# A change to a kernel

A Trainium2 kernel in raw Bass. Each change is traced through the code before it is run; then its result is given, and at the end why.

## The inputs

From the reference program:

~~~python
D_MODEL = 1024
BATCH = 1
SEQ = 1024
DEPTH = 1
DEC_BATCH = 8
DEC_SEQ = 4
PAST_LEN = 4096
PAGE_SIZE = 128
HEAD_DIM = 64
ATT_WIDTH = D_MODEL // 2
N_HEADS_A = ATT_WIDTH // HEAD_DIM
N_IDX_HEADS = 8
D_IDX = 64
IDX_ROPE = 32
ROPE_BASE = 10000.0
TOPK_MAX = 256
Q_BLOCK = 128
NUM_BUCKETS = 32
MAX_DISTANCE = 128
SSM_WIDTH = D_MODEL // 2
SSM_HEAD_DIM = 64
SSM_HEADS = SSM_WIDTH // SSM_HEAD_DIM
SSM_GROUPS = 2
D_STATE = 128
CONV_W = 4
CONV_CH = SSM_WIDTH + 2 * SSM_GROUPS * D_STATE
CHUNK = 128
MIX_WIDTH = ATT_WIDTH + SSM_WIDTH
EPS = 1e-6
SPLIT_WIDTHS = (ATT_WIDTH, ATT_WIDTH, ATT_WIDTH, ATT_WIDTH, N_IDX_HEADS * D_IDX, D_IDX, N_IDX_HEADS, SSM_WIDTH, CONV_CH, SSM_HEADS)
IN_COLS = sum(SPLIT_WIDTHS)
kernel_name = "hymba_dsa_ssd_sandwich_step"
_drawn_inputs = setup_inputs
def setup_inputs(seed: int = 0) -> dict:
    key = jax.random.key(seed)
    ks = jax.random.split(key, 20)
    f32 = jnp.float32
    n_pages = PAST_LEN // PAGE_SIZE
    n_pool = (5 * DEC_BATCH * n_pages + 3) // 4
    def nrm(k, shape, s):
        return jax.random.normal(k, shape, f32) * s
    dt0 = jnp.exp(jax.random.uniform(ks[12], (DEPTH, SSM_HEADS), f32, math.log(1e-3), math.log(1e-1)))
    return {
        "x_prompt": nrm(ks[0], (BATCH, SEQ, D_MODEL), 1.0),
        "x_sample": nrm(ks[1], (DEC_BATCH, DEC_SEQ, D_MODEL), 1.0),
        "cache_k": nrm(ks[2], (DEPTH, n_pool, PAGE_SIZE, N_HEADS_A, HEAD_DIM), 1.0),
        "cache_v": nrm(ks[3], (DEPTH, n_pool, PAGE_SIZE, N_HEADS_A, HEAD_DIM), 1.0),
        "cache_kidx": nrm(ks[4], (DEPTH, n_pool, PAGE_SIZE, D_IDX), 1.0),
        "state_ssm": nrm(ks[5], (DEPTH, DEC_BATCH, SSM_HEADS, SSM_HEAD_DIM, D_STATE), 0.5),
        "state_conv": nrm(ks[6], (DEPTH, DEC_BATCH, CONV_W - 1, CONV_CH), 1.0),
        "page_table": jax.random.permutation(ks[7], n_pool)[:DEC_BATCH * n_pages].reshape(DEC_BATCH, n_pages).astype(jnp.int32),
        "g_pre": 1.0 + nrm(ks[8], (DEPTH, D_MODEL), 0.05),
        "w_in": nrm(ks[9], (DEPTH, D_MODEL, IN_COLS), D_MODEL ** -0.5),
        "conv_w": nrm(ks[10], (DEPTH, CONV_W, CONV_CH), CONV_W ** -0.5),
        "conv_b": nrm(ks[11], (DEPTH, CONV_CH), 0.02),
        "dt_bias": dt0 + jnp.log(-jnp.expm1(-dt0)),
        "a_log": jnp.log(jax.random.uniform(ks[13], (DEPTH, SSM_HEADS), f32, 1.0, 16.0)),
        "d_skip": 1.0 + nrm(ks[14], (DEPTH, SSM_HEADS), 0.1),
        "g_ssm": 1.0 + nrm(ks[15], (DEPTH, SSM_WIDTH), 0.05),
        "w_out": nrm(ks[16], (DEPTH, MIX_WIDTH, D_MODEL), MIX_WIDTH ** -0.5),
        "g_post": 1.0 + nrm(ks[17], (DEPTH, D_MODEL), 0.05),
        "rel_bias": nrm(ks[18], (NUM_BUCKETS, N_HEADS_A), 0.5),
    }
def setup_inputs(seed=0):
    import zlib
    import numpy as np
    out = dict(_drawn_inputs(seed))
    spreads = {}
    factors = {}
    for name, (base, spread) in spreads.items():
        noise = np.random.default_rng([zlib.crc32(name.encode()), seed]).standard_normal(out[name].shape)
        drawn = base * np.exp(spread * noise) if base else spread * noise
        out[name] = __import__('jax').numpy.asarray(drawn.astype(out[name].dtype))
    for name, factor in factors.items():
        out[name] = (out[name] * factor).astype(out[name].dtype)
    return out
~~~

## The kernel

This version passes the check below. Parts that the changes do not touch are left out, as marked.

~~~python
from contextlib import ExitStack
import numpy as np
import concourse.bass as bass
from concourse import mybir
F32 = mybir.dt.float32
F16 = mybir.dt.float16
U32 = mybir.dt.uint32
I32 = mybir.dt.int32
ALU = mybir.AluOpType
ACT = mybir.ActivationFunctionType
X_AXIS = mybir.AxisListType.X
P = 128
# ... lines 13 to 15 left out
NS = BD * TD
# ... lines 17 to 19 left out
NPAGE = PAST // PAGE
H, DH = 8, 64
# ... lines 22 to 40 left out
def shape_constants():
# ... lines 42 to 82 left out
    c["iota"] = np.tile(np.arange(256, dtype=f)[None], (P, 1))
# ... lines 84 to 93 left out
def build(nc, i, o):
# ... lines 95 to 104 left out
    wis = nc.dram_tensor("wi_sample", [NS, H], F32, kind="Internal").ap()
    V = nc.vector
    with ExitStack() as ctx:
        def sb(name, shape, dt=F32):
            return ctx.enter_context(nc.sbuf_tensor(name, shape, dt))
        def sem(name):
            return nc.alloc_semaphore(name=name)
# ... lines 112 to 114 left out
        XB = sb("XB", [P, 9 * 1024])
        R2 = sb("R2", [P, 8192])
        QIT = sb("QIT", [P, 4, SEQ])
        KIT = sb("KIT", [P, ROWS])
        SC = sb("scores", [P, offs[NT]])
        WK = sb("WK", [P, 4096])
        ident = sb("ident_sb", [P, P])
        upto = sb("upto_sb", [P, P])
        after = sb("after_sb", [P, P])
# ... lines 124 to 127 left out
        iota = sb("iota_sb", [P, 256])
# ... lines 129 to 146 left out
        slot31 = sb("slot31", [P, NS])
        nm33 = sb("nm33", [NS, NS + 1])
        qblk = sb("qblk", [P, 4, NS, 2])
        kTs = sb("kTs", [P, 4, NS])
# ... lines 151 to 158 stand in the diff
        dtf = sb("dtf", [P, NT + 1, H])
        Adt = sb("Adt", [P, NT + 1, H])
        ps = ctx.enter_context(nc.psum_tensor("ps", [P, 8, 512], F32))
# ... lines 162 to 202 left out
        newmask, npast = nm33[:, 0:NS], nm33[:, NS:NS + 1]
        hTf = hT[:, :, :].rearrange("p k r -> p (k r)")
# ... lines 205 to 211 stand in the diff
        gate = XB[:, 4096:8192].rearrange("p (t n) -> p t n", t=NT)
        near = WK[:, 0:2048].rearrange("p (h k) -> p h k", h=H)
# ... lines 214 to 219 stand in the diff
        strip = [XB[:, 8192 + 248 * n:8440 + 248 * n] for n in range(4)]
        own = QITf[:, 1536:2048]
# ... lines 222 to 224 left out
        SMx = QITf[:, 2304:2880].rearrange("p (g s) -> p g s", g=2)
        Pback = QITf[:, 2880:3392]
        Pnew = QITf[0:NS, 3392:3648]
# ... lines 228 to 254 left out
        YG = SC[:, :].rearrange("p (t n) -> p t n", t=NT + 1)
# ... lines 256 to 276 left out
        before = nc.snapshot_sems()
# ... lines 278 to 356 left out
        BLOCKS = list(range(FIRST_SEL, NT))
        UNITS = [(n, h) for n in BLOCKS for h in range(H)]
# ... lines 359 to 379 stand in the diff
                engine.wait_ge(s_probs_T, PFILLS[v] + f + 1)
                if 4 * f > n:
                    if n:
# ... lines 383 to 389 stand in the diff
        with nc.Block() as block:
            @block.sync
            def _(sp):
                loads = [(ident, i["ident"]), (upto, i["upto"]), (after, i["after"]), (negdiag, i["negdiag"]),
                         (small, i["small"]), (wselmask, i["wselmask"].rearrange("p (g q) -> p g q", g=2)),
                         (iota, i["iota"]), (iotap, i["iotap"]),
# ... lines 396 to 398 left out
                         (relc[:, 0:TD, :], i["rel_bias"][0:TD].rearrange("(o b) h -> o b h", o=1).to_broadcast([NS, TD, H])),
                         (relc[:, TD:TD + 1, :], i["rel_bias"][NB - 1:NB].rearrange("(o b) h -> o b h", o=1).to_broadcast([NS, 1, H])),
                         (grow, i["g_pre"].to_broadcast([P, D_MODEL]))]
                for dst, src in loads:
                    dst = dst if isinstance(dst, bass.AP) else dst[tuple(slice(None) for _ in src.shape)]
                    sp.dma_start(dst, src).then_inc(s_const, 16)
                for g in range(2):
                    src = i["page_table"][4 * g:4 * g + 4, :].rearrange("b (n o) -> (b n) o", o=1)
                    sp.dma_start(ptab[:, g:g + 1], src).then_inc(s_const, 16)
                for t in range(NT + 1):
                    src = i["x_prompt"][0, t * P:(t + 1) * P, :] if t < NT else i["x_sample"].rearrange("b t d -> (b t) d")
                    sp.dma_start(xt[0:rows(t), t, :], src).then_inc(s_x[t], 16)
# ... lines 411 to 414 left out
                sp.dma_start(ptI[:, :], i["page_table"].rearrange("(o b) n -> o (b n)", o=1).to_broadcast([P, BD * NPAGE])).then_inc(s_table_in, 16)
# ... lines 416 to 421 left out
                for g in range(2):
                    src = wis[g * 16:(g + 1) * 16, :].rearrange("r (h o) -> (r h) o", o=1)
                    sp.dma_start(wif[:, g:g + 1], src).then_inc(s_wi_in, 16)
# ... lines 425 to 502 left out
            def _(pe):
# ... lines 504 to 553 left out
                for u, (n, h) in enumerate(UNITS):
                    if u >= 4:
                        pe.wait_ge(s_relu, u - 3)
                    pair, L = 2 * (u % 4), (n + 1) * P
# ... lines 558 to 580 left out
                for u in range(4):
# ... lines 582 to 584 left out
                    for n in range(4 * u, 4 * u + 4):
                        _, par, tc = SUNITS[n]
# ... lines 587 to 687 left out
            def _(act):
                act.wait_ge(s_ini, 1)
                for t in range(NT + 1):
# ... lines 691 to 694 left out
                    nc.scalar.activation(relu[t % 2][0:m, :], xt[0:m, t, :], ACT.Square,
                                         accum_out=ss[0:m, t:t + 1]).then_inc(s_sq, 1)
# ... lines 697 to 703 left out
                def idx_evac(t):
# ... lines 705 to 709 left out
                    else:
                        for par in range(2):
                            rws = slice(DH * par, DH * par + DH)
                            nc.scalar.copy(QITSh[par][rws].rearrange("p b (t h) -> p h b t", h=H),
                                           ps[rws, 4 + t % 2, 0:H * m].rearrange("p (h b t) -> p h b t", h=H, b=BD)).then_inc(s_idx_T_out, 1)
                    for par in range(2):
                        rws = slice(DH * par, DH * par + DH)
# ... lines 717 to 734 left out
                for u, (n, h) in enumerate(UNITS):
                    L, pair = (n + 1) * P, 2 * (u % 4)
# ... lines 737 to 739 left out
                    src = ps[:, pair:pair + 2, :].rearrange("p a b -> p (a b)")[:, 0:L]
# ... lines 741 to 760 left out
                with act.Fori(0, 2) as j:
                    for half in range(2):
                        for t in range(NT + 1):
# ... lines 764 to 767 left out
                            if t < NT:
                                act.wait_ge(s_mid, j * 16 + half * 8 + t + 1)
                                nc.scalar.activation(sjunk, SS, ACT.Sign, bias=nmid[0:NS, 6:7],
                                                     accum_out=cnt[0:NS, 6:7]).then_inc(s_signs, 1)
# ... lines 772 to 808 left out
            def _(dve):
                V.memset(stat[:, :], 1.0).then_inc(s_ini, 1)
                V.memset(bis[:, :, :], 1.0).then_inc(s_ini, 1)
                for par, (k_rows, q_rows) in enumerate(zip(KITh, QITSh)):
                    rws = slice(DH * (1 - par), DH * (1 - par) + DH)
# ... lines 814 to 876 left out
                for u, (n, h) in enumerate(UNITS):
                    L = (n + 1) * P
# ... lines 879 to 895 left out
                for u in range(4):
# ... lines 897 to 902 left out
                    for n in range(4 * u, 4 * u + 4):
                        _, par, tc = SUNITS[n]
                        a = 64 * (u % 2) + 32 * tc + par
                        dst = SS[:, 0:PAST].rearrange("q (g s) -> q s g", g=NPAGE)[:, a:a + 31:2, :]
                        src = ps[0:NS, 6 + n % 2, :].rearrange("q (s g) -> q s g", g=NPAGE)
# ... lines 908 to 927 left out
                with dve.Fori(0, 2) as j:
                    for q in range(16):
# ... lines 930 to 936 left out
                        for k, n in enumerate(BLOCKS):
                            L = (n + 1) * P
# ... lines 939 to 987 left out
                def page_digits(g):
# ... lines 989 to 991 left out
                    for dst, digit in ((OA[g % 4], slota), (OB[g % 4], slotb)):
                        V.tensor_tensor(dst, digit[:, g, :].rearrange("p (q c) -> p q c", c=1).to_broadcast([P, NS, 16]), i16, ALU.is_equal).then_inc(s_hot, 1)
# ... lines 994 to 1007 left out
                for ct in range(8):
# ... lines 1009 to 1012 left out
                    if ct < len(BLOCKS):
                        k, n = ct, BLOCKS[ct]
                        L = (n + 1) * P
# ... lines 1016 to 1020 left out
                V.tensor_tensor(RWS, ps[:, 5:7, :].rearrange("p a (g q x) -> p (a g) q x", g=2, q=8),
                                iotap[:, 1:9].rearrange("p (g q x) -> p g q x", g=1, x=1).to_broadcast([P, 4, 8, 32]), ALU.mult).then_inc(s_own_digits, 1)
# ... lines 1023 to 1034 left out
        s_far_mask = sem("s_far_mask")
        s_near = sem("s_near")
# ... lines 1037 to 1043 stand in the diff
        s_gate_silu = sem("s_gate_silu")
        s_mask_bias = sem("s_mask_bias")
        s_qk = sem("s_qk")
# ... lines 1047 to 1053 stand in the diff
        s_pv = sem("s_pv")
        s_att = sem("s_att")
# ... lines 1056 to 1058 left out
        s_last_hot = sem("s_last_hot")
# ... lines 1060 to 1065 left out
        s_slot_bias = sem("s_slot_bias")
# ... lines 1067 to 1069 left out
        s_sample_max = sem("s_sample_max")
        s_sample_exp = sem("s_sample_exp")
        s_sample_inverse = sem("s_sample_inverse")
        s_sample_normed = sem("s_sample_normed")
        s_back_T = sem("s_back_T")
        s_back_out = sem("s_back_out")
# ... lines 1076 to 1145 left out
        with nc.Block() as block:
            @block.sync
            def _(sp):
# ... lines 1149 to 1161 left out
                done = 0
# ... lines 1163 to 1187 left out
                sp.dma_start(zt[1], i["g_ssm"].to_broadcast([P, 512])).then_inc(s_g_ssm, 16)
                sp.dma_start(gpost, i["g_post"].to_broadcast([P, D_MODEL])).then_inc(s_g_post, 16)
                ys = o["y_sample"].rearrange("b t d -> (b t) d")
                def load_x(t):
                    src = i["x_prompt"][0, t * P:(t + 1) * P, :] if t < NT else i["x_sample"].rearrange("b t d -> (b t) d")
                    sp.dma_start(xres[t % 4][0:rows(t), :], src).then_inc(s_x_in[t % 4], 16)
# ... lines 1194 to 1216 left out
            def _(pool):
# ... lines 1218 to 1225 left out
                pool.wait_ge(s_near_out, 2)
                for u, (n, h) in enumerate(AUNITS):
# ... lines 1228 to 1234 stand in the diff
                    nc.gpsimd.tensor_tensor(MB[par][:, fw:L], SC[:, offs[n] + fw:offs[n] + L],
                                            near[:, h, 2 * P - nw:2 * P], ALU.add).then_inc(s_mask_bias, 1)
                    for tile in range(NG + 2 * (u - 2), NG + 2 * (u - 1)) if 2 <= u < NS + 2 else ():
                        gather(tile)
                    if u >= AT_NEW + 2:
                        for tile in range(2 * NS + NG + 2 * (u - AT_NEW - 2), 2 * NS + NG + 2 * (u - AT_NEW - 1)):
                            gather(tile)
                for tile in range(2 * NS + NG + 2 * (NA - AT_NEW - 2), 4 * NS):
                    gather(tile)
                pool.wait_ge(s_dt_in, 48)
                for n in range(NT):
# ... lines 1246 to 1248 left out
                    nc.gpsimd.tensor_tensor(dskx[n % 2].rearrange("p (h d) -> p h d", h=H), xN[n % 2].rearrange("p (h d) -> p h d", h=H),
                                            drow[:, 2, :].rearrange("p (h o) -> p h o", o=1).to_broadcast([P, H, DH]), ALU.mult).then_inc(s_skip, 1)
            @block.tensor
            def _(pe):
                pe.wait_ge(s_near, 32)
                for a in range(4):
                    ins = pe.matmul(ps[:, a, :], flip, R2[:, 512 * a:512 * a + 512], start=True, stop=True)
# ... lines 1256 to 1267 stand in the diff
                        ins = pe.transpose(ps[:, 7, (4 * a + c) * NS:(4 * a + c + 1) * NS], src[:, c * P:(c + 1) * P], ident[0:NS, 0:NS])
                ins.then_inc(s_sample_T, 1)
# ... lines 1270 to 1275 left out
                for grp in range(2):
                    pe.transpose(ps[:, 5, 256 + NS * grp:256 + NS * grp + NS], Lnew[:, grp * P:(grp + 1) * P], ident[0:NS, 0:NS])
                for grp in range(2):
                    a, _ = small_at("rep")
                    ins = pe.matmul(ps[:, 5, 320 + 64 * grp:320 + 64 * grp + NS + 1], small[:, a + grp * P:a + (grp + 1) * P], nm33[:, :],
# ... lines 1281 to 1286 left out
                    ins = pe.matmul(ps[0:NS, 6, 192 + H * n:192 + H * n + H], sm(name), Adt[0:NS, NT, :], start=True, stop=True)
                ins.then_inc(s_decay_sums, 1)
# ... lines 1289 to 1328 stand in the diff
                        col = (half * NS + q) * H
                        ins = pe.matmul(ps[:, 7, col:col + H], OHn[q % 2][:, half * P:(half + 1) * P], pbias[:, H * (q % TD):H * (q % TD) + H],
                                        start=True, stop=True)
                    ins.then_inc(s_slot_bias, 1)
                def new_values(grp):
                    if grp:
                        pe.wait_ge(s_own, 1)
                    pe.matmul(ps[:, 7, :], Pnew[:, grp * P:(grp + 1) * P], vs_nat, start=True, stop=False, skip_group_check=True)
# ... lines 1337 to 1346 left out
                def sample_part(step):
                    if step < NS:
                        page_bias(step)
                    elif step == AT_LOGITS:
                        pe.wait_ge(s_slot_logits, 1)
                        for grp in range(2):
                            for half in range(2):
                                ins = pe.transpose(ps[:, 7, grp * 256 + half * P:grp * 256 + half * P + P],
                                                   Lsb[:, half * 256 + grp * P:half * 256 + grp * P + P], ident[:, :])
                        ins.then_inc(s_slot_logits_T, 1)
                    elif step == AT_BACK:
                        pe.wait_ge(s_sample_normed, 2)
                        for grp in range(2):
                            for half in range(2):
                                ins = pe.transpose(ps[:, 7, half * 256 + grp * P:half * 256 + grp * P + P], SMx[:, grp, half * P:(half + 1) * P], ident[:, :])
                        ins.then_inc(s_back_T, 1)
                    elif step == AT_BACKNEW:
                        pe.wait_ge(s_back_out, 1)
                        for grp in range(2):
                            ins = pe.transpose(ps[0:NS, 7, grp * P:(grp + 1) * P], SMx[:, grp, 256:288], ident[:, :])
                        ins.then_inc(s_back_T, 1)
                    elif step == AT_NEW:
                        pe.wait_ge(s_back_out, 2)
                        new_values(0)
                    elif step > AT_NEW:
# ... lines 1372 to 1386 stand in the diff
                    ins = pe.transpose(ps[:, 7, grp * P:(grp + 1) * P], own2[:, grp].rearrange("p c d -> p (c d)"), ident[:, :])
                ins.then_inc(s_own_T, 1)
                def chunk_a(n):
# ... lines 1390 to 1394 left out
                    for c in range(4):
                        pe.transpose(ps[:, 6, c * P:(c + 1) * P], cv[:, c, c0:c0 + P], ident[:, :])
                    if n:
                        pe.wait_ge(s_cb, n)
                    for g in range(2):
                        pe.transpose(ps[:, 2, 256 + g * P:256 + (g + 1) * P], cv[:, 4 + g, c0:c0 + P], ident[:, :])
# ... lines 1401 to 1516 left out
            def _(act):
                act.wait_ge(s_near_T, 1)
                for a in range(2):
                    nc.scalar.copy(near[:, 4 * a:4 * a + 4, :].rearrange("p h k -> p (h k)"),
# ... lines 1521 to 1530 stand in the diff
                act.wait_ge(s_dt_dve, 4)
                nc.scalar.activation(Adt[:, :, :], Adt[:, :, :], ACT.Ln).then_inc(s_dt_act, 1)
                act.wait_ge(s_sample_T, 1)
                for b in range(2):
                    nc.scalar.mul(qblk[64 * b:64 * b + 64, :, :, b],
                                  ps[64 * b:64 * b + 64, 7, 0:4 * NS].rearrange("p (c q) -> p c q", c=4), float(DH) ** -0.5).then_inc(s_sample_out, 1)
                nc.scalar.copy(kTs[:, :, :], ps[:, 7, 4 * NS:8 * NS].rearrange("p (c q) -> p c q", c=4)).then_inc(s_sample_out, 1)
                nc.scalar.activation(gTs[:, :, :], ps[:, 7, 8 * NS:12 * NS].rearrange("p (c q) -> p c q", c=4), ACT.Silu).then_inc(s_sample_att, 1)
                act.wait_ge(s_decay_sums, 1)
                nc.scalar.activation(EX.rearrange("p a t h -> p (a t h)"), ps[:, 6, 0:192], ACT.Exp).then_inc(s_decays, 1)
                nc.scalar.activation(EXs.rearrange("p a h -> p (a h)"), ps[0:NS, 6, 192:192 + 2 * H], ACT.Exp).then_inc(s_decays, 1)
# ... lines 1542 to 1552 stand in the diff
                        act.wait_ge(s_back_out, 1)
                    if q >= 2:
# ... lines 1555 to 1587 stand in the diff
                    act.wait_ge(s_h0_T, b + 1)
                    nc.scalar.copy(H0T[:, b, :], ps[:, 7, :]).then_inc(s_h0_out, 1)
                for n in range(NT):
# ... lines 1591 to 1595 left out
                    nc.scalar.copy(xN[n % 2], ps[:, 6, :]).then_inc(s_chunk_out, 1)
                    nc.scalar.copy(BN[n % 2], ps[:, 2, 256:512]).then_inc(s_chunk_out, 1)
# ... lines 1598 to 1600 left out
                    nc.scalar.activation(segE[n % 2].rearrange("p h l -> p (h l)"), ps[:, 0:2, :].rearrange("p a b -> p (a b)"), ACT.Exp).then_inc(s_seg_exp, 1)
# ... lines 1602 to 1607 left out
                nc.scalar.copy(xN[0], ps[:, 0, :]).then_inc(s_final_out, 1)
                act.wait_ge(s_sample_ssd, 1)
                nc.scalar.copy(xNs, ps[0:NS, 6, :]).then_inc(s_sample_ssd_out, 1)
                nc.scalar.copy(BNs, ps[0:NS, 2, 256:512]).then_inc(s_sample_ssd_out, 1)
                nc.scalar.activation(segEs.rearrange("p h l -> p (h l)"), ps[0:NS, 1, 0:H * NS], ACT.Exp).then_inc(s_sample_ssd_out, 1)
                nc.scalar.activation(cdP[:, :, :].rearrange("p j b -> p (j b)"), ps[:, 1, 256:256 + 4 * BD], ACT.Exp).then_inc(s_chunk_decay, 1)
                act.wait_ge(s_norm_init, 1)
                def ssm_square(n):
                    m = rows(n)
                    act.wait_ge(s_y_gated, n + 1)
                    nc.scalar.activation(segE[n % 2].rearrange("p h l -> p (h l)")[0:m, 0:512], YG[0:m, n, :], ACT.Square,
                                         accum_out=st2[0:m, 0, n:n + 1]).then_inc(s_ssm_squares, 1)
# ... lines 1620 to 1627 left out
                for t in range(NT + 1):
                    m, pair = rows(t), 2 + 2 * (t % 3)
                    if t == NT - 1:
                        act.wait_ge(s_sample_ssm_T, 1)
                        nc.scalar.copy(mixTs[:, 4:8, :], ps[:, NT % 2, 0:4 * NS].rearrange("p (c q) -> p c q", c=4)).then_inc(s_sample_ssm_out, 1)
# ... lines 1633 to 1635 left out
                    nc.scalar.activation(fin[t % 2][0:m, :], ps[0:m, pair:pair + 2, :].rearrange("p a b -> p (a b)"), ACT.Square,
                                         accum_out=st2[0:m, 0, NT + 1 + t:NT + 2 + t]).then_inc(s_out_squares, 1)
                    act.wait_ge(s_out_mean, 2 * t + 2)
                    nc.scalar.activation(st2[0:m, 3, NT + 1 + t:NT + 2 + t], st2[0:m, 2, NT + 1 + t:NT + 2 + t], ACT.Sqrt).then_inc(s_out_root, 1)
# ... lines 1640 to 1647 stand in the diff
                V.tensor_tensor(dtf[:, :, :], DTR[:, :, :], drow[:, 0:1, :].to_broadcast(hb), ALU.add).then_inc(s_dt_dve, 1)
                dve.wait_ge(s_dt_dve, 1)
# ... lines 1650 to 1659 left out
                V.tensor_tensor(Adt[:, :, :], Adt[:, :, :], drow[:, 1:2, :].to_broadcast(hb), ALU.mult).then_inc(s_adt, 1)
                nb3 = nbias.rearrange("k (q h) -> k q h", h=H)
                nt3 = Pnew.rearrange("k (q h) -> k q h", h=H)
                for d in range(TD):
                    dst = nb3 if d == 0 else nt3
                    V.tensor_tensor(dst, sm(f"dist{d}").rearrange("k (q o) -> k q o", o=1).to_broadcast([NS, NS, H]),
                                    relc[:, d:d + 1, :].to_broadcast([NS, NS, H]), ALU.mult).then_inc(s_new_bias, 1)
# ... lines 1667 to 1675 left out
                for grp in range(2):
                    V.tensor_tensor(SMx[:, grp, 256:288], ps[:, 5, 256 + NS * grp:256 + NS * grp + NS], msk[:, grp, 0:NS], ALU.add).then_inc(s_masked, 1)
                def key_logits(q):
                    dve.wait_ge(s_q_row[q % 2], 16 * (q // 2 + 1))
                    if q:
                        dve.wait_ge(s_key_sums, 2 * q)
                    for half in range(2):
                        n = 2 * q + half
                        dve.wait_ge(s_G[n % NG], 16 * (n // NG + 1))
                        V.tensor_tensor(prod[half], G[n % NG], qbc[q % 2], ALU.mult).then_inc(s_G_used, 1)
                    for half in range(2):
                        dve.wait_ge(s_G_used, 2 * q + half + 1)
                        col = (half * NS + q) * H
                        V.tensor_reduce(Lsb[:, col:col + H], prod[half].rearrange("p (h d) -> p h d", h=H), X_AXIS, ALU.add).then_inc(s_key_sums, 1)
                def own_columns(grp):
                    dve.wait_ge(s_G_used, 2 * NS + NS * (grp + 1))
                    if grp:
                        dve.wait_ge(s_own_sums, 2)
                    V.tensor_tensor(own.rearrange("p (h d) -> p h d", h=H), ps[:, 7, :].rearrange("p (h d) -> p h d", h=H),
                                    iotap[:, 9:9 + H].rearrange("p (h o) -> p h o", o=1).to_broadcast([P, H, DH]), ALU.mult).then_inc(s_own, 1)
                    dve.wait_ge(s_own, grp + 1)
                    for c in range(2):
                        V.tensor_reduce(own2[:, grp, c, :], own.rearrange("p (h d) -> p d h", h=H), X_AXIS, ALU.add).then_inc(s_own_sums, 1)
                def sample_part(step):
                    if step == AT_NEW + 1 + NS // 2:
                        own_columns(0)
                    if step == AT_LOGITS:
                        dve.wait_ge(s_key_sums, 2 * NS)
                        dve.wait_ge(s_slot_bias, NS)
                        V.scalar_tensor_tensor(Lsb, Lsb, float(DH) ** -0.5, ps[:, 7, :], ALU.mult, ALU.add).then_inc(s_slot_logits, 1)
                        V.memset(XB[:, 8192:8192 + 4 * 248], 0.0).then_inc(s_strips_zero, 1)
                    elif step == AT_MAX:
                        for grp in range(2):
                            if grp:
                                dve.wait_ge(s_masked, 5)
                            V.tensor_scalar(fmask, iota[:, :], msk[:, grp, NS:NS + 1], NEG, ALU.is_ge, ALU.mult).then_inc(s_masked, 1)
                            dve.wait_ge(s_masked, 4 + 2 * grp)
                            dve.wait_ge(s_slot_logits_T, 1)
                            V.tensor_tensor(SMx[:, grp, 0:256], ps[:, 7, 256 * grp:256 * grp + 256], fmask, ALU.add).then_inc(s_masked, 1)
                        dve.wait_ge(s_masked, 7)
                        V.tensor_reduce(smst[:, 0, :], SMx, X_AXIS, ALU.max).then_inc(s_sample_max, 1)
                        dve.wait_ge(s_sample_max, 1)
                        V.tensor_scalar(smst[:, 1, :], smst[:, 0, :], -1.0, None, ALU.mult).then_inc(s_sample_max, 1)
                    elif step == AT_NORM:
                        dve.wait_ge(s_sample_exp, 2)
                        V.reciprocal(smst[:, 3, :], smst[:, 2, :]).then_inc(s_sample_inverse, 1)
                        dve.wait_ge(s_sample_inverse, 1)
                        for grp in range(2):
# ... lines 1724 to 1739 stand in the diff
                        dve.wait_ge(s_mask_bias, u + 1)
                        if h < 2 and n >= 2:
                            dve.wait_ge(s_far_mask, 2 * (n - 2) + h + 1)
# ... lines 1743 to 1766 stand in the diff
                    return v.rearrange("p (h d) -> p h d", h=H)
                def seg_rhs(n):
                    if n:
                        dve.wait_ge(s_seg, n)
                    V.tensor_tensor(segR, bc(Adt[:, n, :], P, P), upto[:, None, :].to_broadcast([P, H, P]), ALU.mult).then_inc(s_seg_in, 1)
# ... lines 1772 to 1777 left out
                for b in range(2):
                    rws = slice(64 * b, 64 * b + 64)
                    src = ps[rws, 7, 0:256].rearrange("p (q c b) -> p c q b", c=4, b=2)[:, :, :, b]
                    V.tensor_tensor(mixTs[rws, 0:4, :], src, gTs[rws, :, :], ALU.mult).then_inc(s_sample_att, 1)
                def chunk_operands(n):
                    par = n % 2
# ... lines 1784 to 1786 left out
                    V.tensor_tensor(CBm[par], ps[:, 2, 0:256].rearrange("p (g l) -> p g l", g=2), upto[:, None, :].to_broadcast([P, 2, P]), ALU.mult).then_inc(s_cb, 1)
                    V.tensor_tensor(hd(Xd[par]), hd(xN[par]), bc(dtf[:, n, :], P, DH), ALU.mult).then_inc(s_x_dt, 1)
                    dve.wait_ge(s_x_dt, 2 * n + 1)
                    V.tensor_tensor(hd(X2[par]), hd(Xd[par]), bc(EX[:, 1, n, :], P, DH), ALU.mult).then_inc(s_x_dt, 1)
# ... lines 1791 to 1793 left out
                    V.tensor_tensor(E4, E4, CBm[par].rearrange("p g (o l) -> p g o l", o=1).to_broadcast([P, 2, 4, P]), ALU.mult).then_inc(s_cb_decayed, 1)
                def chunk_results(n):
                    par, yg = n % 2, YG[:, n, :]
                    dve.wait_ge(s_y, n + 1)
                    dve.wait_ge(s_skip, n + 1)
                    V.tensor_tensor(yg, ps[:, 3, :], dskx[par], ALU.add).then_inc(s_y_read, 1)
# ... lines 1800 to 1862 left out
                def ssm_norm(first, end, m):
                    dve.wait_ge(s_ssm_squares, end)
                    done = 3 * (first > 0)
# ... lines 1866 to 1920 left out
    ins = {n[3:]: nc.dram_tensor(n, a.shape, mybir.dt.from_np(a.dtype), kind="ExternalInput").ap() for n, a in arrays.items()}
# ... lines 1922 to 1930 left out
~~~

## The check

Each version is built for the chip and then run in the instruction-level simulator with its race detector on. The run must end, and the outputs must be finite and agree with the reference within bounds. A version can fail by a data race, a semaphore race, a deadlock, NaN or inf, wrong values, a read of memory that it has not written, or a refusal by the build. The simulator fills memory that was never written with NaN and refuses most reads of bytes that still belong to an earlier tile.

## Change 1, to the kernel above

~~~diff
--- before.py
+++ after.py
@@ -151,8 +151,8 @@
         gTs = sb("gTs", [P, 4, NS])
         mixTs = sb("mix_ts", [P, 8, NS])
         relc = sb("relc", [NS, TD + 1, H])
-        rs = sb("rs", [P, 2, 2])
-        nmx = sb("nmx", [P, 2, 2])
+        rs = sb("rs", [P, 2, 2, H])
+        nmx = sb("nmx", [P, 2])
         smst = sb("smst", [P, 8, 2])
         msk = sb("msk", [P, 2, NS + 1])
         drow = sb("drow", [P, 3, H])
@@ -205,7 +205,7 @@
         Wf = W[:, :, :, :].rearrange("p a k n -> p (a k n)")
         G = [hTf[:, 512 * n:512 * n + 512] for n in range(NG)]
         qT = Wf[:, 0:4096].rearrange("p (c r) -> p c r", c=4)
-        kT = [Wf[:, 4096:8192].rearrange("p (c r) -> p c r", c=4), hTf[:, 4096:8192].rearrange("p (c r) -> p c r", c=4)]
+        kT = Wf[:, 4096:8192].rearrange("p (c r) -> p c r", c=4)
         vN = XB[:, 0:4096].rearrange("p (t n) -> p t n", t=NT)
         qnat = XB[:, 4096:8192].rearrange("p (t n) -> p t n", t=NT)
         knat = [XB[:, a + 512 * n:a + 512 * n + 512] for a in (2048, 4096) for n in range(4)]
@@ -214,6 +214,8 @@
         nearrev, flip = R2[:, 0:2048].rearrange("p (h k) -> p h k", h=H), R2[:, 2048:2176]
         aout = [WK[:, 3072 + 512 * n:3584 + 512 * n] for n in range(2)]
         lg, Pr, PT, MB = ([R2[:, 2048 * a + 1024 * n:2048 * a + 1024 * n + 1024] for n in range(2)] for a in range(4))
+        Pr += [hTf[:, 4096 + 1024 * n:5120 + 1024 * n] for n in range(2)]
+        PT += [hTf[:, 6144 + 1024 * n:7168 + 1024 * n] for n in range(2)]
         qbc = [QITf[:, 512 * n:512 * n + 512] for n in range(2)]
         prod = [XB[:, 8192 + 512 * n:8704 + 512 * n] for n in range(2)]
         OHn = [QITf[:, 1024 + 256 * n:1280 + 256 * n] for n in range(2)]
@@ -359,21 +361,27 @@
         NU = len(UNITS)
         AUNITS = [(n, h) for n in range(NT) for h in range(H)]
         NA = len(AUNITS)
+        NP = NA // 2
         PFILLS = [0]
         for n, h in AUNITS:
-            PFILLS.append(PFILLS[-1] + (n + 4) // 4 + (h == 2))
+            PFILLS.append(PFILLS[-1] + (n + 4) // 4 + (h == H - 1))
         AT_LOGITS, AT_MAX, AT_NORM, AT_BACK, AT_BACKNEW, AT_NEW = NS, NS + 2, NS + 3, NS + 4, NS + 5, NS + 6
         ACT_BLOCKS = 4
+        def dve_evacuates(v):
+            return AUNITS[v][0] >= ACT_BLOCKS and v % 2 == 1
+        DVE_FILLS = [0]
+        for v in range(NA):
+            for f in range(PFILLS[v + 1] - PFILLS[v]):
+                DVE_FILLS.append(DVE_FILLS[-1] + dve_evacuates(v))
         def evac_wait(engine, fills):
-            by_act = PFILLS[H * ACT_BLOCKS]
-            if fills <= by_act:
-                engine.wait_ge(s_probs_out_act, fills)
-            else:
-                engine.wait_ge(s_probs_out, fills - by_act)
+            if fills > DVE_FILLS[fills]:
+                engine.wait_ge(s_probs_out_act, fills - DVE_FILLS[fills])
+            if DVE_FILLS[fills]:
+                engine.wait_ge(s_probs_out, DVE_FILLS[fills])
         def prob_evac(engine, copy, done, v):
             n, h = AUNITS[v]
-            if v >= 2:
-                engine.wait_ge(s_pv, v - 1)
+            if v >= 4:
+                engine.wait_ge(s_pv, v - 3)
             for f in range(PFILLS[v + 1] - PFILLS[v]):
                 w = min(4, n + 1 - 4 * f) * P
                 bank = 4 + 2 * ((PFILLS[v] + f) % 2)
@@ -383,7 +391,7 @@
                         engine.wait_ge(s_att, n)
                     copy(gateT, ps[:, bank, :]).then_inc(done, 1)
                 else:
-                    copy(PT[v % 2][:, 512 * f:512 * f + w], ps[:, bank, 0:w]).then_inc(done, 1)
+                    copy(PT[v % 4][:, 512 * f:512 * f + w], ps[:, bank, 0:w]).then_inc(done, 1)
         XBANKS = ((0, 1, 2), (3, 4, 7))
         XCOLS = ((0, 512), (512, 512), (SEQ, NS))
         SUNITS = [(u, par, tc) for u in range(4) for par in range(2) for tc in range(2)]
@@ -1037,7 +1045,6 @@
         s_near_T = sem("s_near_T")
         s_near_out = sem("s_near_out")
         s_v_nat = sem("s_v_nat")
-        s_keys_zero = sem("s_keys_zero")
         s_k_T = sem("s_k_T")
         s_k_T_out = sem("s_k_T_out")
         s_gate_in = sem("s_gate_in")
@@ -1047,7 +1054,7 @@
         s_logits = sem("s_logits")
         s_exp = sem("s_exp")
         s_inverse = sem("s_inverse")
-        s_normed = sem("s_normed")
+        s_gate_scaled = sem("s_gate_scaled")
         s_probs_T = sem("s_probs_T")
         s_probs_out = sem("s_probs_out")
         s_probs_out_act = sem("s_probs_out_act")
@@ -1228,7 +1235,7 @@
                     L, par = (n + 1) * P, u % 2
                     fw = L - min(L, 2 * P)
                     if u >= 2:
-                        pool.wait_ge(s_logits, 2 * (u - 1))
+                        pool.wait_ge(s_logits, u - 1)
                     if h < 2 and fw:
                         nc.gpsimd.tensor_copy(MB[par][:, 0:fw], SC[:, offs[n]:offs[n] + fw]).then_inc(s_far_mask, 1)
                     nw = L - fw
@@ -1256,12 +1263,11 @@
                 ins.then_inc(s_near_T, 1)
                 for m in range(8):
                     if m >= 2:
-                        pe.wait_ge(s_k_T_out, 2 * (m - 1))
+                        pe.wait_ge(s_k_T_out, m - 1)
                     for c in range(4):
                         ins = pe.transpose(ps[:, 4 + 2 * (m % 2), c * P:(c + 1) * P], knat[m][:, c * P:(c + 1) * P], ident[:, :])
                     ins.then_inc(s_k_T, 1)
-                pe.wait_ge(s_k_T_out, 16)
-                pe.wait_ge(s_keys_zero, 2)
+                pe.wait_ge(s_k_T_out, 8)
                 pe.wait_ge(s_sample_in, 64)
                 for a, src in enumerate((qs_nat, ks_nat, gs_nat)):
                     for c in range(4):
@@ -1289,40 +1295,46 @@
                 pe.wait_ge(s_decays, 2)
                 pe.wait_ge(s_sample_att, 1)
                 pe.wait_ge(s_masked, 3)
-                def att_qk(u):
-                    n, h = AUNITS[u]
+                def att_qk(p):
+                    n, h = AUNITS[2 * p]
                     L = (n + 1) * P
-                    if u >= 2:
-                        pe.wait_ge(s_logits, 2 * (u - 1))
+                    if p:
+                        pe.wait_ge(s_logits, 2 * p)
                     for c in range(0, L, 512):
                         w = min(512, L - c)
-                        ins = pe.matmul(ps[:, 2 * (u % 2) + c // 512, 0:w], qT[:, h // 2, n * P:(n + 1) * P],
-                                        kT[h % 2][:, h // 2, c:c + w], start=True, stop=True)
-                    ins.then_inc(s_qk, 1)
+                        for e in range(2):
+                            rws = slice(DH * e, DH * e + DH)
+                            ins = pe.matmul(ps[:, 2 * e + c // 512, 0:w], qT[rws, h // 2, n * P:(n + 1) * P],
+                                            kT[rws, h // 2, c:c + w], start=True, stop=True)
+                            if c + w == L:
+                                ins.then_inc(s_qk, 1)
                 def att_T(u):
                     n, h = AUNITS[u]
-                    pe.wait_ge(s_normed, u + 1)
+                    pe.wait_ge(s_exp, u + 1)
                     for f in range(PFILLS[u + 1] - PFILLS[u]):
                         fill = PFILLS[u] + f
                         if fill >= 2:
                             evac_wait(pe, fill - 1)
                         bank = 4 + 2 * (fill % 2)
                         if 4 * f > n:
-                            pe.wait_ge(s_gate_silu, 1)
+                            pe.wait_ge(s_gate_scaled, n + 1)
                             for c in range(4):
                                 ins = pe.transpose(ps[:, bank, c * P:(c + 1) * P], gate[:, n, c * P:(c + 1) * P], ident[:, :])
                         for k in range(4 * f, min(4 * f + 4, n + 1)):
-                            ins = pe.transpose(ps[:, bank, (k % 4) * P:(k % 4 + 1) * P], Pr[u % 2][:, k * P:(k + 1) * P], ident[:, :])
+                            ins = pe.transpose(ps[:, bank, (k % 4) * P:(k % 4 + 1) * P], Pr[u % 4][:, k * P:(k + 1) * P], ident[:, :])
                         ins.then_inc(s_probs_T, 1)
-                def att_pv(u):
-                    n, h = AUNITS[u]
-                    evac_wait(pe, PFILLS[u] + (n + 4) // 4)
+                def att_pv(p):
+                    n, h = AUNITS[2 * p]
+                    evac_wait(pe, PFILLS[2 * p + 1] + (n + 4) // 4)
                     if h == 0 and n:
                         pe.wait_ge(s_att, n)
                     for k in range(n + 1):
-                        ins = pe.matmul(ps[DH * (h % 2):DH * (h % 2) + DH, 5, P * (h // 2):P * (h // 2) + P], vN[:, k, DH * h:DH * h + DH],
-                                        PT[u % 2][:, k * P:(k + 1) * P], start=(k == 0), stop=(k == n))
-                    ins.then_inc(s_pv, 1)
+                        for e in range(2):
+                            ins = pe.matmul(ps[DH * e:DH * e + DH, 5, P * (h // 2):P * (h // 2) + P],
+                                            vN[:, k, DH * (h + e):DH * (h + e) + DH],
+                                            PT[(2 * p + e) % 4][:, k * P:(k + 1) * P], start=(k == 0), stop=(k == n))
+                            if k == n:
+                                ins.then_inc(s_pv, 1)
                 def page_bias(q):
                     pe.wait_ge(s_last_hot, q + 1)
                     for half in range(2):
@@ -1372,15 +1384,17 @@
                         values(step - AT_NEW - 1)
                 pe.wait_ge(s_v_nat, 16)
                 pe.wait_ge(s_near_out, 2)
-                for step in range(NA + 3):
-                    if step < NA:
-                        att_qk(step)
-                    if 2 <= step <= NA + 1:
-                        att_T(step - 2)
-                    if step >= 3:
-                        att_pv(step - 3)
-                    sample_part(step)
-                for q in range(NA + 3 - AT_NEW - 1, NS):
+                for p in range(NP + 2):
+                    if p < NP:
+                        att_qk(p)
+                    if p >= 2:
+                        att_pv(p - 2)
+                    if 1 <= p <= NP:
+                        att_T(2 * p - 2)
+                        att_T(2 * p - 1)
+                    sample_part(2 * p)
+                    sample_part(2 * p + 1)
+                for q in range(2 * (NP + 2) - AT_NEW - 1, NS):
                     values(q)
                 pe.wait_ge(s_own_sums, 4)
                 for grp in range(2):
@@ -1521,10 +1535,8 @@
                                    ps[:, 2 * a:2 * a + 2, :].rearrange("p a k -> p (a k)")).then_inc(s_near_out, 1)
                 for m in range(8):
                     act.wait_ge(s_k_T, m + 1)
-                    for par in range(2):
-                        rws = slice(DH * par, DH * par + DH)
-                        nc.scalar.copy(kT[par][rws, :, m * P:(m + 1) * P],
-                                       ps[rws, 4 + 2 * (m % 2), :].rearrange("p (c r) -> p c r", c=4)).then_inc(s_k_T_out, 1)
+                    nc.scalar.copy(kT[:, :, m * P:(m + 1) * P],
+                                   ps[:, 4 + 2 * (m % 2), :].rearrange("p (c r) -> p c r", c=4)).then_inc(s_k_T_out, 1)
                 act.wait_ge(s_dt_dve, 3)
                 nc.scalar.activation(Adt[:, :, :], Adt[:, :, :], ACT.Exp, scale=-1.0).then_inc(s_dt_act, 1)
                 nc.scalar.activation(drow[:, 1, :], drow[:, 1, :], ACT.Exp).then_inc(s_dt_act, 1)
@@ -1542,11 +1554,13 @@
                 def soft(u):
                     n, h = AUNITS[u]
                     L = (n + 1) * P
-                    act.wait_ge(s_logits, 2 * u + 2)
-                    if u >= 2:
-                        act.wait_ge(s_probs_T, PFILLS[u - 1])
-                    nc.scalar.activation(Pr[u % 2][:, 0:L], lg[u % 2][:, 0:L], ACT.Exp, bias=nmx[:, u % 2, 1:2],
-                                         accum_out=rs[:, u % 2, 0:1]).then_inc(s_exp, 1)
+                    act.wait_ge(s_logits, u + 1)
+                    if u >= 4:
+                        act.wait_ge(s_probs_T, PFILLS[u - 3])
+                    if h == 0 and n >= 2:
+                        act.wait_ge(s_inverse, n - 1)
+                    nc.scalar.activation(Pr[u % 4][:, 0:L], lg[u % 2][:, 0:L], ACT.Exp, bias=nmx[:, u % 2:u % 2 + 1], scale=-1.0,
+                                         accum_out=rs[:, n % 2, 0, h:h + 1]).then_inc(s_exp, 1)
                 def fill_strips(q):
                     if q == 0:
                         act.wait_ge(s_strips_zero, 1)
@@ -1555,33 +1569,30 @@
                         act.wait_ge(s_G_used, 2 * NS + 2 * (q - 1))
                     for half in range(2):
                         nc.scalar.copy(strip[(2 * q + half) % 4][:, 120:128], Pback[:, half * 256 + q * H:half * 256 + q * H + H]).then_inc(s_strips, 1)
-                def normalise(u):
-                    L = (AUNITS[u][0] + 1) * P
-                    act.wait_ge(s_inverse, u + 1)
-                    nc.scalar.mul(Pr[u % 2][:, 0:L], Pr[u % 2][:, 0:L], rs[:, u % 2, 1:2]).then_inc(s_normed, 1)
-                for step in range(NA):
-                    soft(step)
-                    if step:
-                        normalise(step - 1)
-                    if step >= 2 and AUNITS[step - 2][0] < ACT_BLOCKS:
-                        prob_evac(act, nc.scalar.copy, s_probs_out_act, step - 2)
-                    if step == 2:
+                for p in range(NP + 1):
+                    for e in range(2):
+                        u = 2 * p + e
+                        if p < NP:
+                            soft(u)
+                        if p and not dve_evacuates(u - 2):
+                            prob_evac(act, nc.scalar.copy, s_probs_out_act, u - 2)
+                    if p == 1:
                         act.wait_ge(s_gate_in, 16)
                         nc.scalar.activation(gate, gate, ACT.Silu).then_inc(s_gate_silu, 1)
-                    if step == AT_MAX:
-                        act.wait_ge(s_sample_max, 2)
-                        for grp in range(2):
-                            nc.scalar.activation(SMx[:, grp, :], SMx[:, grp, :], ACT.Exp, bias=smst[:, 1, grp:grp + 1],
-                                                 accum_out=smst[:, 2, grp:grp + 1]).then_inc(s_sample_exp, 1)
-                    elif step == AT_BACK:
-                        act.wait_ge(s_back_T, 1)
-                        nc.scalar.copy(Pback, ps[:, 7, :]).then_inc(s_back_out, 1)
-                    elif step == AT_BACKNEW:
-                        act.wait_ge(s_back_T, 2)
-                        nc.scalar.copy(Pnew, ps[0:NS, 7, 0:256]).then_inc(s_back_out, 1)
-                    if step >= AT_NEW:
-                        fill_strips(step - AT_NEW)
-                normalise(NA - 1)
+                    for step in (2 * p, 2 * p + 1) if p < NP else ():
+                        if step == AT_MAX:
+                            act.wait_ge(s_sample_max, 2)
+                            for grp in range(2):
+                                nc.scalar.activation(SMx[:, grp, :], SMx[:, grp, :], ACT.Exp, bias=smst[:, 1, grp:grp + 1],
+                                                     accum_out=smst[:, 2, grp:grp + 1]).then_inc(s_sample_exp, 1)
+                        elif step == AT_BACK:
+                            act.wait_ge(s_back_T, 1)
+                            nc.scalar.copy(Pback, ps[:, 7, :]).then_inc(s_back_out, 1)
+                        elif step == AT_BACKNEW:
+                            act.wait_ge(s_back_T, 2)
+                            nc.scalar.copy(Pnew, ps[0:NS, 7, 0:256]).then_inc(s_back_out, 1)
+                        if step >= AT_NEW:
+                            fill_strips(step - AT_NEW)
                 for q in range(NA - AT_NEW, NS):
                     fill_strips(q)
                 def carried_evac(b):
@@ -1640,8 +1651,6 @@
             @block.vector
             def _(dve):
                 hb = [P, NT + 1, H]
-                for par in range(2):
-                    V.memset(kT[par][DH * (1 - par):DH * (1 - par) + DH], 0.0).then_inc(s_keys_zero, 1)
                 V.memset(st2, 1.0).then_inc(s_norm_init, 1)
                 V.memset(ones, 1.0).then_inc(s_adt, 1)
                 dve.wait_ge(s_dt_in, 48)
@@ -1724,16 +1733,20 @@
                             V.tensor_scalar(SMx[:, grp, :], SMx[:, grp, :], smst[:, 3, grp:grp + 1], None, ALU.mult).then_inc(s_sample_normed, 1)
                 def finish_block(n):
                     dve.wait_ge(s_pv, 8 * (n + 1))
-                    evac_wait(dve, PFILLS[H * n + 3])
+                    evac_wait(dve, PFILLS[H * n + H])
                     if n >= 2:
                         dve.wait_ge(s_att_stored[n % 2], 16 * (n // 2))
                     V.tensor_tensor(aout[n % 2], ps[:, 5, :], gateT, ALU.mult).then_inc(s_att, 1)
-                def invert_sum(u):
-                    dve.wait_ge(s_exp, u + 1)
-                    V.reciprocal(rs[:, u % 2, 1:2], rs[:, u % 2, 0:1]).then_inc(s_inverse, 1)
-                for step in range(NA + 3):
-                    u = step
-                    if u < NA:
+                def scale_gate(n):
+                    dve.wait_ge(s_exp, H * (n + 1))
+                    V.reciprocal(rs[:, n % 2, 1, :], rs[:, n % 2, 0, :]).then_inc(s_inverse, 1)
+                    dve.wait_ge(s_inverse, n + 1)
+                    dve.wait_ge(s_gate_silu, 1)
+                    g3 = gate[:, n, :].rearrange("p (h d) -> p h d", h=H)
+                    V.tensor_tensor(g3, g3, rs[:, n % 2, 1, :].rearrange("p (h o) -> p h o", o=1).to_broadcast([P, H, DH]),
+                                    ALU.mult).then_inc(s_gate_scaled, 1)
+                for p in range(NP + 2):
+                    for u in (2 * p, 2 * p + 1) if p < NP else ():
                         n, h = AUNITS[u]
                         L = (n + 1) * P
                         dve.wait_ge(s_qk, u + 1)
@@ -1743,24 +1756,23 @@
                         if u >= 2:
                             dve.wait_ge(s_exp, u - 1)
                         src = ps[:, 2 * (u % 2):2 * (u % 2) + 2, :].rearrange("p a b -> p (a b)")[:, 0:L]
-                        V.tensor_tensor_reduce(lg[u % 2][:, 0:L], src, MB[u % 2][:, 0:L], 1.0, -3.0e38, ALU.add, ALU.max,
-                                               nmx[:, u % 2, 0:1]).then_inc(s_logits, 1)
-                        dve.wait_ge(s_logits, 2 * u + 1)
-                        V.tensor_scalar(nmx[:, u % 2, 1:2], nmx[:, u % 2, 0:1], -1.0, None, ALU.mult).then_inc(s_logits, 1)
-                        if u < NS:
-                            q = u
-                            if q >= 2:
-                                dve.wait_ge(s_slot_bias, q - 1)
-                            V.tensor_scalar(OHn[q % 2], iota[:, :], slot31[:, q:q + 1], None, ALU.is_equal).then_inc(s_last_hot, 1)
-                    if 1 <= step <= NA:
-                        invert_sum(step - 1)
-                    if 2 <= step <= NA + 1 and AUNITS[step - 2][0] >= ACT_BLOCKS:
-                        prob_evac(dve, V.tensor_copy, s_probs_out, step - 2)
-                    if step >= 3 and AUNITS[step - 3][1] == H - 1:
-                        finish_block(AUNITS[step - 3][0])
-                    if step < NS:
-                        key_logits(step)
-                    sample_part(step)
+                        V.tensor_tensor_reduce(lg[u % 2][:, 0:L], src, MB[u % 2][:, 0:L], -1.0, 3.0e38, ALU.add, ALU.min,
+                                               nmx[:, u % 2:u % 2 + 1]).then_inc(s_logits, 1)
+                    for q in (2 * p, 2 * p + 1) if 2 * p < NS else ():
+                        if q >= 2:
+                            dve.wait_ge(s_slot_bias, q - 1)
+                        V.tensor_scalar(OHn[q % 2], iota[:, :], slot31[:, q:q + 1], None, ALU.is_equal).then_inc(s_last_hot, 1)
+                    if p and p % 4 == 0:
+                        scale_gate(p // 4 - 1)
+                    for v in (2 * p - 2, 2 * p - 1) if 1 <= p <= NP else ():
+                        if dve_evacuates(v):
+                            prob_evac(dve, V.tensor_copy, s_probs_out, v)
+                    if p >= 5 and p % 4 == 1:
+                        finish_block((p - 5) // 4)
+                    for step in (2 * p, 2 * p + 1):
+                        if step < NS:
+                            key_logits(step)
+                        sample_part(step)
                 def bc(v, m, w):
                     return v.rearrange("p (h o) -> p h o", o=1).to_broadcast([m, H, w])
                 def hd(v):
~~~

### Trace

1. Hunks in order.
 - `rs` becomes [P,2,2,H] and `nmx` becomes [P,2], a net growth of 104 bytes per partition.
 - `kT` becomes one buffer in Wf 4096:8192. hTf 4096:8192 becomes `Pr[2..3]` and `PT[2..3]`.
 - `PFILLS` puts the gate fill at h==7. `DVE_FILLS`, `dve_evacuates`, `evac_wait` and `prob_evac` are redefined, with `PT[v % 4]`.
 - `s_keys_zero` and `s_normed` go; `s_gate_scaled` comes.
 - Pool waits `s_logits, u - 1`.
 - PE: `s_k_T_out` counts to 8. `att_qk` and `att_pv` work in pairs (banks 0-3 and 5), `att_T` uses banks 4 and 6, and the loop has 34 trips.
 - ACT: one key copy per m, `soft` with scale=-1, `normalise` gone, loop by pairs.
 - DVE: memset gone, negated logits with min, `scale_gate`, loop by pairs.

2. Keys. ACT copies `kT[:, :, m*P:...]` from bank 4+2(m%2), one increment per m, 8 in all. PE for m=2 waits 1 and for m=7 waits 6, then 8 before going on. Every byte of the 4096 columns is written before the first `att_qk`. The removed zeros are unnecessary only if no product spans both heads. `qT[rws, h // 2]` and `kT[rws, h // 2]` both start at 0 or both at 64, so each product has K=64 and one head.

3. Do the two row tiles meet in a PSUM bank? e=0 writes bank 0 + c//512 and e=1 writes bank 2 + c//512, so the banks differ. The Trainium skill's tensor page forbids only different row tiles in one bank, and states that matmuls complete in program order. For L=1024 the c=512 trip increments `s_qk` at e=0, then e=1, giving 2p+1 and 2p+2. DVE unit u waits u+1 and reads 2*(u%2) onwards. The next pair waits `s_logits, 2*p`, which means both logits are read. Closed.

4. Logit arithmetic. `V.tensor_tensor_reduce(..., -1.0, 3.0e38, ALU.add, ALU.min, nmx)` yields lg = -(x+mask) and nmx = min(lg) = -max, if the scale applies to the sum. The old call had scale 1.0 and does not settle this; the Trainium skill does not say. Under that reading, exp(-lg + nmx) = exp(x - max). Masked entries become large positive and exp gives 0. The slots lg and nmx [u%2] are rewritten only after `s_exp, u-1`, which is soft(u-2). MB is rewritten at Pool after `s_logits, u-1`, which covers units 0..u-2. Closed.

5. Sums. `rs[:, n%2, 0, h]` is written by soft. At h==0, n>=2 it waits `s_inverse, n-1`, the reciprocal of block n-2, so the slot was read. scale_gate(n) runs at p=4(n+1): p=4 gives 0 and p=32 gives 7. It waits s_exp 8(n+1), inverts, waits its own `s_inverse`, waits the Silu, and multiplies `g3` in place. The gate thus carries 1/sum per head, while PV is unnormalised. `finish_block` multiplies the two, so the algebra holds. The reciprocal of n+2 rewrites rs[...,1,:] after the gate multiply of n. finish_block(n) has passed `evac_wait(PFILLS[8n+8])`, which includes the gate transpose that waited `s_gate_scaled, n+1`. Ordered.

6. Fills. Unit (0,7) has (4//4)+1=2 fills, and f=1 gives 4>0, the gate. Unit (4,7) has 3: f=1 gives 4>4 false, f=2 gives 8>4 the gate. `DVE_FILLS` counts fills of odd units with n>=4. `evac_wait(fills)` asks ACT for fills minus that count and DVE for that count, matching one increment per fill on each engine. PE fill f reuses the bank of f-2 and waits `fill - 1` fills. This holds for both engines.

7. Four slots. The evacuation of v waits `s_pv, v-3`, so pv(v-4) is done; increments come e=0 then e=1. soft(u) waits `s_probs_T, PFILLS[u-3]`, so unit u-4 is transposed. PE computes pv(p-2) before att_T(2p-2), so v-4 is reached first. Its wait `PFILLS[2p+1] + (n+4)//4` covers the odd unit's prob fills but not the gate, which is enough.

8. Do interleaved PV groups disturb each other? e=0 writes partitions 0-63 and e=1 writes 64-127 of bank 5. The skill's PSUM page clears bits per bank × quadrant and calls groups in different quadrants independent. Earlier heads' columns keep their data. For h==0 of block n PE waits `s_att, n`, after DVE has read the bank. Closed for the chip. Whether the group check agrees is not printed.

9. Does att_T(7) with `s_gate_scaled, 1` close a cycle? PE trip 4: qk(4), pv(2), att_T(6), att_T(7). DVE trip 4: logits 8 and 9 need qk(4), already issued, and masks up to Pool unit 9. OHn 8, 9 need page_bias(6), (7) from PE trip 3; then scale_gate(0) needs soft(7), from ACT trip 3. None needs PE trip 4's transposes. A middle trip, p=24: Pool's mask 49 follows its gathers at u=48, whose slots (if a gather waits for the tile NG earlier) need values(8), PE step 47, trip 23. Free again.

10. Sample steps. p=17: DVE step 34 computes the max, and step 35 waits `s_sample_exp, 2`. ACT gives that after soft(34), evac(32), soft(35), of which evac(32) needs only PE's att_T(32). p=18: PE step 36 transposes, and step 37 waits `s_back_out, 1`. ACT reaches step 36 after evac(34), which PE passed earlier in the trip. Step 55 (p=27): own_columns(0) waits 96, i.e. values(15) at PE step 54; PE step 55 can wait for it. DVE's evac(53) comes before, so PE is free. No cycle.

11. Tail. PE has 68 steps, with values 0..28 inside and `range(29, 32)` after. ACT has 64 steps, fills 0..25, then 26..31. values(26) at PE step 65 needs fill 26, which follows evac(62); att_T(62) precedes it. DVE p=32 scales gate 7 and evacuates 63; p=33 finishes block 7. OHn runs to q=31 at p=15. All counts end.

12. Lifetimes. ACT's Silu at p=1 precedes the first scaling by its semaphore. The new `Pr[2..3]`/`PT[2..3]` start in a block after hTf's earlier readers. `G` lies below 4096 only if NG<=8; that line is left out, but kT[1] lived there beside it. What later reuses hTf 4096:8192 or the gate region, and on which wait, is left out. PT[3] is read until the last pv and the gate until the last unit, later than before. A wait on `s_att` 8 would cover both. Hidden waits on `s_k_T_out` or `s_probs_out` cannot be judged.

13. Weighing. No printed line shows a failure. The riskiest new access is the late gate transpose, read after an in-place scaling. It closes on `pe.wait_ge(s_gate_scaled, n + 1)` without a cycle. The remaining doubt is reuse of hTf and gate after attention, the check's view of interleaved groups, and the place where the -1.0 scale applies. The forecast is a pass.

Verdict before the run: it passes the check (chance of passing: 75 in 100).

### Result

The version passed the check. It also gave the right result on a Trainium2 chip.

## Why change 1 passed

A near version failed with a data race:

~~~text
RaceCondition: Single-core race (core 0)
READ(KIT) without proper synchronization with prior op WRITE(KIT) which is Activation instruction #345, but this READ is only synchronized with Activation instructions through #344.
Prior Instruction I-6925 : ACT TensorCopy wait:S[s_probs_T]>=9 out=[dt.float32@KIT_set+256:[[1056, 128], [1, 512]]] in=[dt.float32@ps_set+2048:[[4096, 128], [1, 512]]]  update:S[s_probs_out_act]++1
Current Instruction I-7736 : DVE TensorTensor wait:S[s_probs_out_act]>=3 out=[dt.float32@WK_set+3072:[[4096, 128], [1, 512]]] in=[dt.float32@ps_set+2560:[[4096, 128], [1, 512]], dt.float32@KIT_set+256:[[1056, 128], [1, 512]]] op=AluOpType.mult  update:S[s_att]++1
~~~

From that version to this one:

~~~diff
--- before.py
+++ after.py
@@ -1734,5 +1734,5 @@
                 def finish_block(n):
                     dve.wait_ge(s_pv, 8 * (n + 1))
-                    evac_wait(dve, PFILLS[H * n + 3])
+                    evac_wait(dve, PFILLS[H * n + H])
                     if n >= 2:
                         dve.wait_ge(s_att_stored[n % 2], 16 * (n // 2))
~~~

The easiest place to break is the read of `gateT` in `finish_block`. The change moves the gate fill from `h == 2` to `h == H - 1`, because the gate must first carry the sums of all eight heads. For block 0, units 0 to 6 have one fill each and unit 7 has two, so the gate is the 9th fill and `PFILLS[8]` is 9. `evac_wait(dve, PFILLS[H * n + H])` therefore waits for 9 ACT evacuations.

`s_pv` cannot stand in for it: `att_pv(3)` waits only `PFILLS[7] + 1`, which is 8 evacuations, without the gate.

The near version kept `PFILLS[H * n + 3]`, now 3. Its message shows this: the ACT copy into `KIT` waits `s_probs_T` >= 9, while the DVE multiply waits `s_probs_out_act` >= 3 and is ordered only through ACT instruction #344, one before the copy #345. In the kernel before the change the gate was the 4th fill and `PFILLS[3]` was 4, so the same line was right there.

The rule, from the code and the message: the wait must count up to the fill that writes the bytes read.

The trace in hindsight. The forecast was right. Step 5 quotes the deciding wait, but uses it for the gate transpose and the reuse of `rs`; it does not say that the same wait orders the ACT copy into `gateT` before DVE reads it. Step 7 does note that the `att_pv` wait leaves out the gate. Step 13 ranks the transpose wait as riskiest instead. The recounted numbers hold, and no step reasons falsely about the code. One citation in step 3 is misplaced: the rule against different row tiles in one bank stands on the PSUM page, while the tensor page gives the completion in program order. The pass settles the doubts on where -1.0 applies in step 4, the check's view of interleaved groups in step 8, and, for this run, the later reuse of hTf and gate in step 12, which rested on left-out lines.

To carry over. When a fill moves to a later place in a counted sequence, recompute every wait that indexes the prefix sum for it, and check that no neighbouring semaphore, such as the one for the products, is taken to cover that fill.
